# Modulated block: Hyena convolutions, bidirectional SSD scan, MLP, final norm

A Trainium2 kernel in Tile, and a series of changes to it. Each change is traced through the code, then its result is given.

The kernel streams weights from HBM, splits them into high and low `F32R` parts, and accumulates projections on TensorE in PSUM, while VectorE and ScalarE do most of the elementwise work. Around the projections it runs the Hyena filter spectra, a chunked scan over eight head pairs, two long convolutions, the gated output projection and a four-block MLP. Four late modulation vectors, `modR`, come from the generator `ada_it`: each `ada(n)` advances it n steps, and the code calls `ada` from the `CT` loop, the scan loop, `fill_x2`, the `wo_tile` loop and `up`. Tiles come from tagged pools, among them 21 slots of `b4` and a single PSUM slot of `pada`. Order between engines follows from the recorded accesses of each tile, and a tile waiting for a slot waits for the release of an earlier tile of its tag.

## The inputs

The reference program's inputs, by name, type and shape:

~~~text
x: float32 [1, 256, 2048]
c: float32 [1, 2048]
ctx: float32 [1, 256, 2048]
c_ctx: float32 [2048]
w_ada: float32 [1, 2048, 12288]
b_ada: float32 [1, 12288]
norm1_w: float32 [1, 2048]
w_in: float32 [1, 2048, 5664]
hy_conv_w: float32 [1, 3, 3072]
hy_conv_b: float32 [1, 3072]
filt_w1: float32 [1, 33, 64]
filt_b1: float32 [1, 64]
filt_freq: float32 [1, 64]
filt_w2: float32 [1, 64, 64]
filt_b2: float32 [1, 64]
filt_w3: float32 [1, 64, 4096]
hy_bias: float32 [1, 2, 1024]
hy_norm_w: float32 [1, 1024]
ssd_conv_w: float32 [1, 3, 1536]
ssd_conv_b: float32 [1, 1536]
dt_bias: float32 [1, 2, 16]
a_log: float32 [1, 2, 16]
ssd_d: float32 [1, 16]
ssd_norm_w: float32 [1, 1024]
w_out: float32 [1, 2048, 2048]
norm2_w: float32 [1, 2048]
w_mlp1: float32 [1, 2048, 8192]
w_mlp2: float32 [1, 8192, 2048]
final_norm_w: float32 [2048]
~~~

## The kernel

This version passes the check below.

~~~python
import math
import numpy as np
import concourse.bass as bass
import concourse.bacc as bacc
import concourse.tile as tile
from concourse import mybir
from concourse.bass_utils import run_bass_kernel_spmd
F32 = mybir.dt.float32
F32R = mybir.dt.float32r
AF = mybir.ActivationFunctionType
ALU = mybir.AluOpType
D = 2048
L = 256
KT = 16
EPS = 1e-6
MAGIC = 12582912.0
PC = {}
_off = 0
for _n, _w in (("bada", 96), ("n1w", 16), ("n2w", 16), ("fnw", 16), ("hcw", 72), ("hcb", 24), ("scw", 36),
               ("scb", 12), ("hyb", 16), ("hnw", 8), ("ssd", 8), ("snw", 8), ("c", 16), ("cc", 16)):
    PC[_n] = (_off, _w)
    _off += _w
NPC = _off
CS = {}
_off = 0
for _n, _w in (("ident", 128), ("ones", 128), ("tle", 128), ("tge", 128), ("ugt", 128), ("ult", 128),
               ("fc", 256), ("fs", 256), ("gc", 256), ("gs", 256), ("sel4", 4), ("sel2", 4), ("sel64", 32),
               ("strip", 63)):
    CS[_n] = (_off, _w)
    _off += _w
NCS = _off
def shape_constants():
    a = np.zeros((128, NCS), np.float64)
    def put(name, v):
        o, w = CS[name]
        a[:v.shape[0], o:o + w] = v
    i = np.arange(128)
    put("ident", np.eye(128))
    put("ones", np.ones((128, 128)))
    put("tle", i[:, None] <= i[None, :])
    put("tge", i[:, None] >= i[None, :])
    put("ugt", i[:, None] > i[None, :])
    put("ult", i[:, None] < i[None, :])
    w = 2 * np.pi * (i + 0.5) / 512
    n = 2 * i[None, :] + np.arange(2)[:, None]
    ang = n[:, :, None] * w[None, None, :]
    put("fc", np.concatenate([np.cos(ang[0]), np.cos(ang[1])], axis=1))
    put("fs", np.concatenate([np.sin(ang[0]), np.sin(ang[1])], axis=1))
    put("gc", np.concatenate([np.cos(ang[0]).T, np.cos(ang[1]).T], axis=1) / 256)
    put("gs", np.concatenate([np.sin(ang[0]).T, np.sin(ang[1]).T], axis=1) / 256)
    s4 = np.zeros((128, 4))
    for v, r in enumerate((0, 32, 1, 33)):
        s4[r, v] = 1
        s4[r + 64, v] = 1
    put("sel4", s4)
    s2 = np.zeros((128, 4))
    for j in range(4):
        s2[32 * j, j] = 1
    put("sel2", s2)
    s6 = np.zeros((128, 32))
    for r in range(64):
        s6[r, r % 32] = 1
    put("sel64", s6)
    st = np.zeros((128, 63))
    st[:, 31] = 1
    put("strip", st)
    cst = a.astype(np.float32)
    f32 = np.float32
    t = np.linspace(0.0, 1.0, L, dtype=f32)
    wv = (f32(2.0 * math.pi) * np.arange(L, dtype=f32) / f32(L)).astype(f32)
    f = np.linspace(1e-4, 15, 16, dtype=f32)
    fw = (f[None, :] * wv[:, None]).astype(f32).astype(np.float64)
    feats = np.concatenate([t[:, None], np.cos(fw), -np.sin(fw)], axis=1)
    order = np.concatenate([np.arange(0, L, 2), np.arange(1, L, 2)])
    featsT = np.ascontiguousarray(feats[order].T.astype(f32))
    dl = np.abs(np.linspace(math.log(1e-2) / 1.5, math.log(1e-2) / 0.3, 1024, dtype=f32)).astype(np.float64)
    env = np.exp(-t.astype(np.float64)[:, None] * dl[None, :])[order]
    env = np.ascontiguousarray(env.reshape(2, 128, 1024).astype(f32))
    return cst, featsT, env
NB4 = 21
BOOST = 400
LATE = 2000
ADA = (0, 0, 1, 0)
AR = (5, 4, 2, 1, 2)
def build(tc, A, out, mark=lambda s: None):
    nc = tc.nc
    V, S, G, T = nc.vector, nc.scalar, nc.gpsimd, nc.tensor
    pools = []
    def pool(**kw):
        p = tc.tile_pool(**kw)
        pools.append(p)
        return p.__enter__()
    cn = pool(name="cn", bufs=1)
    wp = pool(name="wp", bufs=1)
    bp = pool(name="bp", bufs=1)
    tp = pool(name="tp", bufs=1)
    pp = pool(name="pp", bufs=1, space=bass.MemoryType.PSUM)
    def mk(p, name, cols, bufs, dt=F32):
        def f(d=dt):
            return p.tile([128, cols], d, name=name, tag=name, bufs=bufs)
        return f
    raw = mk(wp, "raw", 2048, 3)
    hl = mk(wp, "hl", 1024, 6, F32R)
    ra = mk(wp, "ra", 1024, 2)
    b4 = mk(bp, "b4", 1024, NB4)
    t2 = mk(tp, "t2", 512, 8)
    t1 = mk(tp, "t1", 256, 4)
    g1 = mk(tp, "g1", 256, 3)
    psum = mk(pp, "ps", 512, 4)
    pgemm = mk(pp, "pg", 512, 3)
    pada = mk(pp, "pa", 512, 1)
    xc = [bp.tile([128, 1024], F32, name=f"xc{i}") for i in range(8)]
    def mm(o, l, r, start, stop):
        T.matmul(o, l, r, start=start, stop=stop)
    def split(src, cols=1024):
        h, l = hl(), hl()
        with tc.high_priority(BOOST):
            S.copy(h[:, :cols], src)
            V.tensor_sub(l[:, :cols], src, h[:, :cols])
        return h, l
    def b4split(src):
        hi, lo = b4(F32R), b4(F32R)
        S.copy(hi, src)
        V.tensor_sub(lo, src, hi)
        return hi, lo
    def sl4(tiles, i):
        return tiles[i // 4][:, 256 * (i % 4):256 * (i % 4) + 256]
    mark('parameters and constants')
    pc = cn.tile([128, NPC], F32, name="pc")
    nc.sync.dma_start(pc, A["pcols"])
    fpt = b4()
    fp = fpt[:, 0:195]
    ft = fpt[0:33, 256:512]
    nc.sync.dma_start(fp[0:33, 0:64], A["filt_w1"])
    nc.sync.dma_start(fp[0:64, 64:192], A["filt_w2"])
    nc.sync.dma_start(fp[:, 192:195], A["filtp"])
    nc.sync.dma_start(ft, A["featsT"])
    cst = cn.tile([128, NCS], F32, name="cst")
    nc.sync.dma_start(cst, A["cst"])
    rep = cn.tile([128, 64], F32, name="rep")
    nc.sync.dma_start(rep, A["rep"])
    fw3 = []
    for o in range(2):
        fw3.append(b4())
        nc.sync.dma_start(fw3[o], A["filt_w3"][o])
    env = []
    for par in range(2):
        env.append(b4())
        nc.sync.dma_start(env[par], A["env"][par])
    xq, cq = xc[0:4], xc[4:8]
    for src, tiles in (("xT", xq), ("cT", cq)):
        for q in range(4):
            nc.sync.dma_start(tiles[q], A[src][:, 1024 * q:1024 * q + 1024])
    def P(name, i, n=1):
        o = PC[name][0] + i
        return pc[:, o:o + n]
    def C(name, lo=0, hi=None):
        o, w = CS[name]
        return cst[:, o + lo:o + (w if hi is None else hi)]
    mark('silu(c), silu(c_ctx) as stat')
    csT = cn.tile([128, KT, 32], F32, name="csT")
    G.memset(csT, 0.0)
    th = cn.tile([128, 32], F32, name="th")
    hc = cn.tile([128, 32], F32, name="hc")
    V.tensor_scalar(hc, P("c", 0, 32), 0.5, None, op0=ALU.mult)
    S.activation(th, P("c", 0, 32), AF.Tanh, scale=0.5)
    for j in range(2):
        V.scalar_tensor_tensor(csT[:, :, j], th[:, 16 * j:16 * j + 16], 1.0, hc[:, 16 * j:16 * j + 16],
                               op0=ALU.add, op1=ALU.mult)
    sw = cn.tile([128, 48], F32, name="sw")
    V.tensor_scalar(sw, pc[:, PC["scw"][0]:PC["scw"][0] + 48], 0.5, None, op0=ALU.mult)
    def rstd_of(ss, rows, n):
        v, s, r = t1()[:rows], t1()[:rows], t1()[:rows]
        V.tensor_scalar(v, ss, 1.0 / n, EPS, op0=ALU.mult, op1=ALU.add)
        S.activation(s, v, AF.Sqrt)
        V.reciprocal(r, s)
        V.tensor_mul(s, v, r)
        V.tensor_mul(s, s, r)
        V.tensor_scalar(s, s, -0.5, 1.5, op0=ALU.mult, op1=ALU.add)
        V.tensor_mul(r, r, s)
        return r
    def colsum(chunks, pt):
        ps = pt()
        V.memset(ps, 0.0) if len(chunks) < 4 else None
        n = len(chunks[0])
        for i in range(n):
            for j, ch in enumerate(chunks):
                mm(ps[32 * j:32 * j + 32, :], C("ones", 0, 32), ch[i], i == 0, i == n - 1)
        return columns(ps, pt)
    def columns(ps, pt, sel="sel2"):
        ev = tp.tile([128, 512], F32, name="ev", tag="ev", bufs=1) if pt is pada else t2()
        S.copy(ev, ps)
        po = pt()[:, :16]
        for m in range(4):
            mm(po[:, 4 * m:4 * m + 4], ev[:, 128 * m:128 * m + 128], C(sel), True, True)
        return po, ev
    mark('hyena filters and their spec')
    def sine_layer(ps, bcol, o):
        n = ps.shape[0]
        u, k, r = t1()[0:n], t1()[0:n], t1()[0:n]
        V.tensor_scalar(u, ps, bcol, fp[0:n, 193:194], op0=ALU.add, op1=ALU.mult)
        V.tensor_scalar(k, u, 1.0 / (2 * math.pi), MAGIC, op0=ALU.mult, op1=ALU.add)
        V.tensor_scalar(k, k, MAGIC, None, op0=ALU.subtract)
        V.scalar_tensor_tensor(r, k, -6.28125, u, op0=ALU.mult, op1=ALU.add)
        V.scalar_tensor_tensor(r, k, -(2 * math.pi - 6.28125), r, op0=ALU.mult, op1=ALU.add)
        V.tensor_scalar(r, r, 3.1415925, -3.1415925, op0=ALU.min, op1=ALU.max)
        S.activation(o, r, AF.Sin)
    hdt = b4()
    hd1, hdS, hdD = hdt[0:64, 0:256], hdt[:, 256:512], hdt[:, 512:768]
    ps = psum()[0:64, 0:256]
    mm(ps, fp[0:33, 0:64], ft, True, True)
    sine_layer(ps, fp[0:64, 192:193], hd1)
    ps = psum()[:, 0:256]
    mm(ps, fp[0:64, 64:192], hd1, True, True)
    sine_layer(ps, fp[:, 194:195], hdS)
    V.memset(hdS[64:128, 0:1], 0.0)
    V.tensor_copy(hdD[0:64], hdS[0:64])
    V.tensor_scalar(hdD[64:128], hdS[64:128], -1.0, None, op0=ALU.mult)
    def norm_in(tiles):
        acc = None
        for q in range(4):
            sq = b4()
            S.activation(sq, tiles[q], AF.Square)
            if acc is None:
                acc = sq
            else:
                G.tensor_add(acc, acc, sq)
        ps = pgemm()[:, :256]
        for k in range(4):
            mm(ps, C("ones"), acc[:, 256 * k:256 * k + 256], k == 0, k == 3)
        r = rstd_of(ps, 128, D)
        for q in range(4):
            v = tiles[q].rearrange("p (k t) -> p k t", k=4)
            V.tensor_mul(v, v, r.unsqueeze(1).broadcast_to([128, 4, 256]))
    KP, KM, HS = {}, {}, {}
    absum = []
    for o in range(2):
        for hf in range(2):
            fsl = slice(512 * hf, 512 * hf + 512)
            hs, hd = b4(), b4()
            HS[o, hf] = (hs, hd)
            am = t2()
            absum.append([am])
            for par in range(2):
                psl = slice(512 * par, 512 * par + 512)
                tl = slice(128 * par, 128 * par + 128)
                for dst, w in ((hs, hdS), (hd, hdD)):
                    ps = psum()
                    mm(ps, w[:, tl], fw3[o][:, fsl], True, True)
                    V.tensor_mul(dst[:, psl], ps, env[par][:, fsl])
                a, b = t2(), am if par == 0 else t2()
                S.activation(a, hs[:, psl], AF.Abs)
                S.activation(b, hd[:, psl], AF.Abs)
                V.tensor_tensor(b, a, b, op=ALU.max)
                if par == 1:
                    G.tensor_add(am, am, b)
        norm_in((xq, cq)[o])
    hyr = t2()
    nc.sync.dma_start(hyr, A["hyrow"])
    rn = cn.tile([128, 16], F32, name="rn")
    po, rows = colsum(absum, psum)
    V.scalar_tensor_tensor(rows, rows, EPS, hyr, op0=ALU.add, op1=ALU.mult)
    V.tensor_scalar(rn, po.rearrange("p (m j) -> p j m", j=4), EPS, None, op0=ALU.add)
    V.reciprocal(rn, rn)
    for o in range(2):
        for hf in range(2):
            kp, km = b4(), b4()
            KP[o, hf], KM[o, hf] = kp, km
            j = 2 * o + hf
            for half, (src, F) in enumerate(zip(HS[o, hf], ("fc", "fs"))):
                pe, po = psum(), psum()
                mm(pe, C(F, 0, 128), src[:, 0:512], True, half == 1)
                if half == 0:
                    mm(pe, C("sel2", j, j + 1).broadcast_to([128, 128]), rows, False, True)
                mm(po, C(F, 128, 256), src[:, 512:1024], True, True)
                e = t2()
                S.copy(e, po)
                V.tensor_add(kp[:, 512 * half:512 * half + 512], pe, e)
                V.tensor_sub(km[:, 512 * half:512 * half + 512], pe, e)
    mark('modulation, h, and the proje')
    modL = cn.tile([128, 2, KT], F32, name="modL")
    modC = cn.tile([128, 2, KT], F32, name="modC")
    hL_ = []
    NS = 10
    dacc = cn.tile([64, 512], F32, name="dacc")
    dw = t2()
    nc.sync.dma_start(dw, A["wD"])
    ut = {}
    def unit_acc(u):
        s = (u + 2) % 10
        if s // 2 not in ut:
            ut[s // 2] = (xc[0], xc[4])[s // 2] if s < 4 else b4()
        return ut[s // 2][:, 512 * (s % 2):512 * (s % 2) + 512]
    def ada_first(q):
        pa = pada()
        for k2 in range(8):
            w = raw()
            with tc.high_priority(BOOST if q else 0):
                nc.sync.dma_start(w, A["ada1"][q, k2])
                for k in range(2):
                    kt = 2 * k2 + k
                    for ch in range(2):
                        j = 2 * k + ch
                        mm(pa[32 * j:32 * j + 32, :], csT[:, kt, :],
                           w[:, 1024 * k + 512 * ch:1024 * k + 512 * ch + 512], k2 == 0, k2 == 7)
            yield pa
    nxt = ada_first(0)
    for q in range(4):
        for pa in nxt:
            pass
        nxt = ada_first(q + 1) if q < 3 else iter(())
        po, _ = columns(pa, pada, "sel4")
        sl = slice(4 * q, 4 * q + 4)
        pv = po.rearrange("p (m v) -> p v m", v=4)
        for v, mod in ((2, modC), (0, modL)):
            V.tensor_add(mod[:, 0, sl], pv[:, v], P("bada", 4 * q, 4))
            V.tensor_add(mod[:, 1, sl], pv[:, v + 1], P("bada", 16 + 4 * q, 4))
            V.scalar_tensor_tensor(mod[:, 1, sl], mod[:, 1, sl], 1.0, P("n1w", 4 * q, 4), op0=ALU.add, op1=ALU.mult)
        hq = {}
        for nm, tiles, mod in (("C", cq, modC), ("L", xq, modL)):
            x = tiles[q]
            for k in range(4):
                kt = 4 * q + k
                xs = x[:, 256 * k:256 * k + 256]
                V.tensor_scalar(xs, xs, mod[:, 1, kt:kt + 1], mod[:, 0, kt:kt + 1], op0=ALU.mult, op1=ALU.add)
            hq[nm] = b4split(x)
        hL_.append(hq["L"])
        dh = tp.tile([128, 4, 128], F32R, name="dh", tag="dh", bufs=1)
        G.memset(dh.bitcast(F32), 0.0)
        dv = dw[:, 128 * q:128 * q + 128].rearrange("p (k c) -> p k c", k=4)
        S.copy(dh[:, :, 0:32], dv)
        V.tensor_sub(dh[:, :, 32:64], dv, dh[:, :, 0:32])
        ps = pgemm()
        for ci, nm in enumerate("CL"):
            hi, lo = hq[nm]
            o = ps[:, 256 * ci:256 * ci + 256]
            for k in range(4):
                rs = slice(256 * k, 256 * k + 256)
                mm(o, dh[:, k], hi[:, rs], k == 0, False)
                mm(o, dh[:, k], lo[:, rs], False, k == 3)
        if q == 0:
            S.copy(dacc, ps[0:64])
        else:
            V.tensor_add(dacc, ps[0:64], dacc)
        for g in range(5):
            w = ra()
            nc.sync.dma_start(w, A["wS"][q][:, 1024 * g:1024 * g + 1024])
            wh, wl = split(w)
            for uu in range(2):
                u = 2 * g + uu
                ps = pgemm()
                for ci, nm in enumerate("CL"):
                    hi, lo = hq[nm]
                    o = ps[:, 256 * ci:256 * ci + 256]
                    for k in range(4):
                        ws = slice(512 * uu + 128 * k, 512 * uu + 128 * k + 128)
                        rs = slice(256 * k, 256 * k + 256)
                        mm(o, wh[:, ws], hi[:, rs], k == 0, False)
                        mm(o, wh[:, ws], lo[:, rs], False, False)
                        mm(o, wl[:, ws], hi[:, rs], False, k == 3)
                if q == 0:
                    S.copy(unit_acc(u), ps)
                else:
                    V.tensor_add(unit_acc(u), ps, unit_acc(u))
            for _ in range(2):
                pa = next(nxt, None) or pa
    mark('a raw tile of 16 blocks of w')
    def gemm16(dram, blocks):
        w = raw()
        with tc.high_priority(BOOST):
            nc.sync.dma_start(w, dram)
        for hf in range(2):
            wh, wl = split(w[:, 1024 * hf:1024 * hf + 1024])
            for i in range(8):
                o, (hi, lo), st, sp = blocks[8 * hf + i]
                ws = slice(128 * i, 128 * i + 128)
                mm(o, wh[:, ws], hi, st, False)
                mm(o, wh[:, ws], lo, False, False)
                mm(o, wl[:, ws], hi, False, sp)
    def part(parts, k):
        hi, lo = parts[k // 4]
        s = slice(256 * (k % 4), 256 * (k % 4) + 256)
        return hi[:, s], lo[:, s]
    def unit(dram, parts):
        ps = pgemm()[:, :256]
        gemm16(dram, [(ps, part(parts, k), k == 0, k == 15) for k in range(16)])
        return ps
    mark('the other modulation vectors')
    modR = cn.tile([128, 4, KT], F32, name="modR")
    def finish(v, po, j0, nj):
        d = modR[:, v].rearrange("p (j m) -> p j m", j=4)[:, j0:j0 + nj]
        V.tensor_add(d, po.rearrange("p (m j) -> p j m", j=4)[:, 0:nj],
                     P("bada", 32 + 16 * v, 16).rearrange("p (j m) -> p j m", j=4)[:, j0:j0 + nj])
        if v == 2:
            V.scalar_tensor_tensor(d, d, 1.0, P("n2w", 0, 16).rearrange("p (j m) -> p j m", j=4)[:, j0:j0 + nj],
                                   op0=ALU.add, op1=ALU.mult)
    def ada_vector(v):
        for h in range(2):
            acc = b4()
            for kt in range(KT):
                w = ra()
                nc.sync.dma_start(w, A["ada2"][v, kt][:, 1024 * h:1024 * h + 1024])
                c = csT[:, kt, 0:1]
                if kt == 0:
                    V.tensor_scalar(acc, w, c, None, op0=ALU.mult)
                else:
                    V.scalar_tensor_tensor(acc, w, c, acc, op0=ALU.mult, op1=ALU.add)
                yield
            finish(v, colsum([[acc[:, 0:512]], [acc[:, 512:1024]]], pada)[0], 2 * h, 2)
    def ada_tensor(v):
        ps = pada()
        for kt in range(KT):
            for h in range(2):
                w = ra()
                nc.sync.dma_start(w, A["ada2"][v, kt][:, 1024 * h:1024 * h + 1024])
                for j in range(2):
                    jj = 2 * h + j
                    mm(ps[32 * jj:32 * jj + 32, :], csT[:, kt, :], w[:, 512 * j:512 * j + 512], kt == 0, kt == 15)
                yield
        finish(v, columns(ps, pada)[0], 0, 4)
    def ada_all():
        for v, e in enumerate(ADA):
            yield from (ada_tensor if e else ada_vector)(v)
    ada_it = ada_all()
    def ada(n):
        p = tc.cur_priority
        tc.cur_priority = p + LATE
        for _ in range(n):
            next(ada_it, None)
        tc.cur_priority = p
    mark('centred convolution of three')
    def taps(y, src, w0, w2, rw):
        a = y.rearrange("p (r t) -> p r t", t=rw)
        b = src.rearrange("p (r t) -> p r t", t=rw)
        V.scalar_tensor_tensor(a[:, :, 1:], b[:, :, :rw - 1], w0, a[:, :, 1:], op0=ALU.mult, op1=ALU.add)
        V.scalar_tensor_tensor(a[:, :, :rw - 1], b[:, :, 1:], w2, a[:, :, :rw - 1], op0=ALU.mult, op1=ALU.add)
    def conv_silu(u, acc, o=None):
        y, tt = t2(), t2()
        S.activation(y, acc, AF.Identity, bias=sw[:, 36 + u:37 + u], scale=sw[:, 12 + u:13 + u])
        w0, w2 = sw[:, u:u + 1], sw[:, 24 + u:25 + u]
        taps(y[:, :256], acc[:, :256], w0, w2, 256)
        taps(y[:, 256:], acc[:, 256:], w0, w2, 64)
        S.activation(tt, y, AF.Tanh)
        o = y if o is None else o
        V.scalar_tensor_tensor(o, tt, 1.0, y, op0=ALU.add, op1=ALU.mult)
        return o
    mark('dt of all four chunks, token')
    dtt = cn.tile([128, 4, 32], F32, name="dtt")
    da = cn.tile([128, 4, 32], F32, name="da")
    neg = cn.tile([128, 32], F32, name="neg")
    S.activation(neg, rep[:, 32:64], AF.Exp)
    ps = psum()[:, :128]
    for c in range(4):
        mm(ps[:, 32 * c:32 * c + 32], dacc[:, 128 * c:128 * c + 128], C("sel64")[0:64], True, True)
    spt = [t2(), t2()]
    v, e, s, u2 = [spt[0][:, 128 * i:128 * i + 128] for i in range(4)]
    pl = spt[1][:, 0:128]
    V.tensor_add(v.rearrange("p (c h) -> p c h", c=4), ps.rearrange("p (c h) -> p c h", c=4),
                 rep[:, 0:32].unsqueeze(1).broadcast_to([128, 4, 32]))
    S.activation(e, v, AF.Abs)
    S.activation(e, e, AF.Exp, scale=-1.0)
    V.tensor_scalar(s, e, 2.0, None, op0=ALU.add)
    V.reciprocal(s, s)
    V.tensor_mul(s, s, e)
    V.tensor_mul(u2, s, s)
    V.tensor_scalar(pl, u2, 2.0 / 17, 2.0 / 15, op0=ALU.mult, op1=ALU.add)
    for n in (13, 11, 9, 7, 5, 3, 1):
        V.tensor_mul(pl, pl, u2)
        V.tensor_scalar(pl, pl, 2.0 / n, None, op0=ALU.add)
    V.tensor_mul(pl, pl, s)
    dtf = dtt.rearrange("p c h -> p (c h)")
    V.scalar_tensor_tensor(dtf, v, 0.0, pl, op0=ALU.max, op1=ALU.add)
    V.scalar_tensor_tensor(da, dtt, -1.0, neg.unsqueeze(1).broadcast_to([128, 4, 32]), op0=ALU.mult, op1=ALU.mult)
    mark('decays: exp of sums of da, e')
    ps = psum()[:, :192]
    f, b = slice(0, 16), slice(16, 32)
    def dsum(col, n, terms):
        for i, (m, r) in enumerate(terms):
            mm(ps[:, col:col + n], C(m), r, i == 0, i == len(terms) - 1)
    dsum(0, 32, [("tle", da[:, 2:4, f])])
    dsum(32, 32, [("tge", da[:, 2:4, b])])
    dsum(64, 16, [("ugt", da[:, 2, f])])
    dsum(80, 16, [("ugt", da[:, 0, f]), ("ones", da[:, 1, f])])
    dsum(96, 16, [("ugt", da[:, 1, f])])
    dsum(112, 16, [("ult", da[:, 0, b])])
    dsum(128, 16, [("ult", da[:, 1, b]), ("ones", da[:, 0, b])])
    dsum(144, 16, [("ult", da[:, 3, b])])
    dsum(160, 16, [("ones", da[:, 2, f])])
    dsum(176, 16, [("ones", da[:, 3, b])])
    ex = cn.tile([128, 192], F32, name="ex")
    S.activation(ex, ps, AF.Exp)
    wst = cn.tile([128, 6, 16], F32, name="wst")
    V.tensor_mul(wst[:, 0], ex[:, 64:80], dtt[:, 2, f])
    V.tensor_mul(wst[:, 1:3], ex[:, 80:112].rearrange("p (c h) -> p c h", c=2), dtt[:, 0:2, f])
    V.tensor_mul(wst[:, 3:5], ex[:, 112:144].rearrange("p (c h) -> p c h", c=2), dtt[:, 0:2, b])
    V.tensor_mul(wst[:, 5], ex[:, 144:160], dtt[:, 3, b])
    mark('B of both streams, C of the ')
    BT = [b4(), b4()]
    for g in range(2):
        bt = conv_silu(8 + g, unit_acc(8 + g), BT[g][:, 0:512])
        ps = psum()
        for c in range(4):
            T.transpose(ps[:, 128 * c:128 * c + 128], bt[:, 128 * c:128 * c + 128], C("ident"))
        S.copy(BT[g][:, 512:1024], ps)
    CT = cn.tile([128, 512], F32, name="CT").rearrange("p (g t) -> p g t", g=2)
    for g in range(2):
        ps = unit(A["wL"][g], hL_)
        u = 10 + g
        y, tt = g1(), g1()
        S.activation(y, ps, AF.Identity, bias=sw[:, 36 + u:37 + u], scale=sw[:, 12 + u:13 + u])
        taps(y, ps, sw[:, u:u + 1], sw[:, 24 + u:25 + u], 64)
        S.activation(tt, y, AF.Tanh)
        V.scalar_tensor_tensor(CT[:, g], tt, 1.0, y, op0=ALU.add, op1=ALU.mult)
        ada(AR[0])
    CBf, CBb = [cn.tile([128, 512], F32, name=f"CB{i}") for i in range(2)]
    ps = psum()
    for c in range(2):
        for g in range(2):
            mm(ps[:, 256 * c + 128 * g:256 * c + 128 * g + 128],
               BT[g][:, 256 + 128 * c:384 + 128 * c], CT[:, g, 128 * c:128 * c + 128], True, True)
    pv = ps.rearrange("p (x l) -> p x l", x=4)
    for dst, m in ((CBf, "tle"), (CBb, "tge")):
        V.tensor_mul(dst.rearrange("p (x l) -> p x l", x=4), pv, C(m).unsqueeze(1).broadcast_to([128, 4, 128]))
    CBv = [x.rearrange("p (c g l) -> p c g l", c=2, g=2) for x in (CBf, CBb)]
    mark('the scan, two heads at a tim')
    yS = [xc[0], xc[4]]
    def scan_unit(i):
        g = i // 4
        h2 = slice(2 * i, 2 * i + 2)
        xs = conv_silu(i, unit_acc(i))
        E = []
        for d in range(2):
            R = t2()
            G.tensor_tensor(R.rearrange("p (c h l) -> p c h l", c=2, h=2),
                            C("tle" if d == 0 else "tge").unsqueeze(1).unsqueeze(1).broadcast_to([128, 2, 2, 128]),
                            da[:, 2:4, 16 * d + 2 * i:16 * d + 2 * i + 2].unsqueeze(3).broadcast_to([128, 2, 2, 128]),
                            op=ALU.mult)
            ps = psum()
            mm(ps, C("ugt" if d == 0 else "ult"), R, True, True)
            S.activation(R, ps, AF.Exp)
            for c in range(2):
                for h in range(2):
                    hs = slice(256 * c + 128 * h, 256 * c + 128 * h + 128)
                    dc = 16 * d + 2 * i + h
                    V.scalar_tensor_tensor(R[:, hs], R[:, hs], dtt[:, 2 + c, dc:dc + 1], CBv[d][:, c, g],
                                           op0=ALU.mult, op1=ALU.mult)
            E.append(R)
        V.tensor_add(E[0], E[0], E[1])
        Gt = E[0]
        pt = psum()
        for n, c in enumerate((2, 0, 1, 3)):
            T.transpose(pt[:, 128 * n:128 * n + 128], xs[:, 128 * c:128 * c + 128], C("ident"))
        xt = t1()
        S.copy(xt.rearrange("p (c f) -> p c f", c=2),
               pt.rearrange("p (c f) -> p c f", c=4)[:, 0::3])
        xw = [t2(), t2()]
        for d in range(2):
            V.tensor_mul(xw[d][:, 0:384].rearrange("p (c h f) -> p c h f", c=3, h=2),
                         pt[:, 128 * d:128 * d + 384].rearrange("p (c h f) -> p c h f", c=3, h=2),
                         wst[:, 3 * d:3 * d + 3, h2].unsqueeze(3).broadcast_to([128, 3, 2, 64]))
        pS = psum()
        Bt = BT[g][:, 512:1024]
        def st(col, terms):
            for n, (c, w) in enumerate(terms):
                mm(pS[:, col:col + 128], Bt[:, 128 * c:128 * c + 128], w, n == 0, n == len(terms) - 1)
        st(0, [(0, xw[0][:, 128:256]), (1, xw[0][:, 256:384])])
        st(384, [(0, xw[1][:, 0:128]), (1, xw[1][:, 128:256])])
        st(256, [(2, xw[0][:, 0:128])])
        st(128, [(3, xw[1][:, 256:384])])
        Sx = t2()
        pS2 = pS.rearrange("p (c f) -> p c f", c=4)
        S.copy(Sx.rearrange("p (c f) -> p c f", c=4)[:, 0::3], pS2[:, 0::3])
        for d, (src, add) in enumerate(((0, 256), (384, 128))):
            for h in range(2):
                o = slice(add + 64 * h, add + 64 * h + 64)
                V.scalar_tensor_tensor(Sx[:, o], Sx[:, src + 64 * h:src + 64 * h + 64],
                                       ex[:, 160 + 16 * d + 2 * i + h:161 + 16 * d + 2 * i + h], pS[:, o],
                                       op0=ALU.mult, op1=ALU.add)
        po = psum()
        yo = t2()
        for c in range(2):
            mm(po[:, 256 * c:256 * c + 256], CT[:, g, 128 * c:128 * c + 128], Sx[:, 256 * c:256 * c + 256], True, True)
            V.tensor_mul(yo[:, 256 * c:256 * c + 256].rearrange("p (d h f) -> p d h f", d=2, h=2),
                         po[:, 256 * c:256 * c + 256].rearrange("p (d h f) -> p d h f", d=2, h=2),
                         ex[:, 0:64].rearrange("p (d c h) -> p d c h", d=2, c=2)[:, :, c, h2]
                         .unsqueeze(3).broadcast_to([128, 2, 2, 64]))
        yp = psum()
        for c in range(2):
            o = yp[:, 128 * c:128 * c + 128]
            for d in range(2):
                mm(o, yo[:, 256 * c + 128 * d:256 * c + 128 * d + 128], C("ident"), d == 0, False)
            for h in range(2):
                mm(o[64 * h:64 * h + 64], xt[:, 128 * c + 64 * h:128 * c + 64 * h + 64],
                   Gt[:, 256 * c + 128 * h:256 * c + 128 * h + 128], False, True)
        V.scalar_tensor_tensor(sl4(yS, i), xs[:, 256:512], P("ssd", i), yp[:, 0:256], op0=ALU.mult, op1=ALU.add)
    def hy_unit(j, dst):
        ps = unit(A["wL"][2 + j], hL_)
        S.activation(dst, ps, AF.Identity, bias=P("hcb", j), scale=P("hcw", 24 + j))
        taps(dst, ps, P("hcw", j), P("hcw", 48 + j), 64)
    vT, x1, x2 = [xc[1], xc[5]], [xc[2], xc[6]], [xc[3], xc[7]]
    for i in range(8):
        scan_unit(i)
        for n in (2 * i, 2 * i + 1):
            hy_unit(n, sl4(vT if n < 8 else x1, n % 8))
            ada(AR[1])
    mark('long convolution of one orde')
    def long_conv(o, z, gate, filler):
        for hf in range(2):
            zt = b4()
            for par in range(2):
                ps = psum()
                for i in range(4):
                    T.transpose(ps[:, 128 * i:128 * i + 128],
                                z[hf].rearrange("p (k t r) -> p k t r", k=4, r=2)[:, i, :, par], C("ident"))
                S.copy(zt[:, 512 * par:512 * par + 512], ps)
            ZP, ZM = b4(), b4()
            for h, F in enumerate(("fc", "fs")):
                pe, po = psum(), psum()
                mm(pe, C(F, 0, 128), zt[:, 0:512], True, True)
                mm(po, C(F, 128, 256), zt[:, 512:1024], True, True)
                e = t2()
                S.copy(e, po)
                sl = slice(512 * h, 512 * h + 512)
                V.tensor_add(ZP[:, sl], pe, e)
                V.tensor_sub(ZM[:, sl], pe, e)
            filler()
            res = []
            for Z, K in ((ZP, KP[o, hf]), (ZM, KM[o, hf])):
                a, m = b4(), t2()
                V.tensor_mul(a[:, 0:512], Z[:, 0:512], K[:, 0:512])
                V.tensor_mul(m, Z[:, 512:1024], K[:, 512:1024])
                V.tensor_sub(a[:, 0:512], a[:, 0:512], m)
                m = t2()
                V.tensor_mul(a[:, 512:1024], Z[:, 0:512], K[:, 512:1024])
                V.tensor_mul(m, Z[:, 512:1024], K[:, 0:512])
                V.tensor_add(a[:, 512:1024], a[:, 512:1024], m)
                res.append(a)
            pev, pod = ZP, ZM
            V.tensor_add(pev, res[0], res[1])
            V.tensor_sub(pod, res[0], res[1])
            for i2 in range(2):
                ps = psum()
                for ii in range(2):
                    i = 2 * i2 + ii
                    for par, src in enumerate((pev, pod)):
                        oo = ps[:, 256 * ii + 128 * par:256 * ii + 128 * par + 128]
                        mm(oo, src[:, 128 * i:128 * i + 128], C("gc", 128 * par, 128 * par + 128), True, False)
                        mm(oo, src[:, 512 + 128 * i:512 + 128 * i + 128], C("gs", 128 * par, 128 * par + 128), False, True)
                for ii in range(2):
                    i = 4 * hf + 2 * i2 + ii
                    gv = sl4(gate, i).rearrange("p (t r) -> p r t", r=2)
                    V.scalar_tensor_tensor(gv, ps[:, 256 * ii:256 * ii + 256].rearrange("p (r t) -> p r t", r=2),
                                           rn[:, 8 * o + i:8 * o + i + 1], gv, op0=ALU.mult, op1=ALU.mult)
            filler()
    def fill_x2():
        for _ in range(2):
            n = next(x2_it)
            hy_unit(16 + n, sl4(x2, n))
            ada(AR[2])
    x2_it = iter(range(8))
    long_conv(0, vT, x1, fill_x2)
    mark('gate, norm and split of the ')
    ySp = []
    z_it = iter(range(8))
    pz = []
    def z_unit():
        i = next(z_it)
        ps = unit(A["wL"][26 + i], hL_)
        tt, sq = g1(), g1()
        S.activation(tt, ps, AF.Tanh, scale=0.5)
        V.scalar_tensor_tensor(tt, tt, 1.0, ps, op0=ALU.add, op1=ALU.mult)
        yl = sl4(yS, i)
        V.scalar_tensor_tensor(yl, tt, 0.5, yl, op0=ALU.mult, op1=ALU.mult)
        S.activation(sq, yl, AF.Square)
        if i % 4 == 0:
            pz.append(pada()[:, :256])
        mm(pz[-1], C("ones"), sq, i % 4 == 0, i % 4 == 3)
        if i % 4 == 3:
            r = rstd_of(pz[-1], 128, 512)
            for k in range(i - 3, i + 1):
                V.scalar_tensor_tensor(sl4(yS, k), sl4(yS, k), P("snw", k), r, op0=ALU.mult, op1=ALU.mult)
            ySp.append(b4split(yS[i // 4]))
    def fill_z():
        z_unit()
        z_unit()
    long_conv(1, x1, x2, fill_z)
    mark('output projection and gated ')
    xr = []
    def wo_tile(phase, j, parts):
        pss = pgemm()
        if phase == 0 and j % 2 == 0:
            xr.append(b4())
            nc.sync.dma_start(xr[-1], A["xT"][:, 512 * j:512 * j + 1024])
        gemm16(A["wO"][phase, j], [(pss[:, 256 * (n // 8):256 * (n // 8) + 256], part(parts, n % 8), n % 8 == 0,
                                    n % 8 == 7) for n in range(16)])
        for n in range(2):
            i = 2 * j + n
            xl = sl4(xr, i)
            V.scalar_tensor_tensor(xl, pss[:, 256 * n:256 * n + 256], modR[:, 0, i:i + 1], xl, op0=ALU.mult, op1=ALU.add)
            if phase == 1:
                sumsq(i)
    ss = cn.tile([128, 256], F32, name="ss")
    def sumsq(i):
        if i == 0:
            S.activation(ss, sl4(xr, i), AF.Square)
        else:
            sq = g1()
            S.activation(sq, sl4(xr, i), AF.Square)
            V.tensor_add(ss, ss, sq)
    mark('norm and split of the long c')
    pn = pada()[0:32, 0:256]
    for i in range(8):
        sq = t1()
        S.activation(sq, sl4(x2, i), AF.Square)
        mm(pn, C("strip", 31 - i, 63 - i), sq, i == 0, i == 7)
    rh = rstd_of(pn, 32, 128)
    yHp = []
    for hf in range(2):
        for i4 in range(4):
            i = 4 * hf + i4
            ps = psum()[:, :256]
            mm(ps, C("ident", i, i + 1)[0:32].broadcast_to([32, 128]), rh, True, True)
            V.scalar_tensor_tensor(sl4(x2, i), sl4(x2, i), P("hnw", i), ps, op0=ALU.mult, op1=ALU.mult)
        yHp.append(b4split(x2[hf]))
    for phase in range(2):
        for j in range(8):
            wo_tile(phase, j, (ySp, yHp)[phase])
            ada(AR[3])
    ada(AR[4])
    def rstd_all():
        ps = psum()[:, :256]
        mm(ps, C("ones"), ss, True, True)
        return rstd_of(ps, 128, D)
    r = rstd_all()
    h2 = []
    for q in range(4):
        h = b4()
        for k in range(4):
            i = 4 * q + k
            hv = h[:, 256 * k:256 * k + 256]
            V.scalar_tensor_tensor(hv, sl4(xr, i), modR[:, 2, i:i + 1], r, op0=ALU.mult, op1=ALU.mult)
            S.activation(hv, hv, AF.Identity, bias=modR[:, 1, i:i + 1])
        h2.append(b4split(h))
    mark('MLP, 2048 hidden channels at')
    hid = {}
    def up(blk):
        for q in range(4):
            h = b4()
            for k in range(4):
                u = 4 * q + k
                ps = unit(A["w1"][16 * blk + u], h2)
                hv = h[:, 256 * k:256 * k + 256]
                S.activation(hv, ps, AF.Relu)
                V.tensor_mul(hv, hv, hv)
                ada(2)
            hid[blk, q] = b4split(h)
    def down(blk):
        parts = [hid[blk, q] for q in range(4)]
        for i in range(16):
            ps = unit(A["w2"][16 * blk + i], parts)
            xl = sl4(xr, i)
            V.scalar_tensor_tensor(xl, ps, modR[:, 3, i:i + 1], xl, op0=ALU.mult, op1=ALU.add)
            if blk == 3:
                sumsq(i)
    for blk in range(4):
        up(blk)
        if blk == 0:
            ada(200)
        down(blk)
    r = rstd_all()
    ov = out.rearrange("(k p) t -> p k t", p=128)
    for q in range(4):
        for k in range(4):
            i = 4 * q + k
            xl = sl4(xr, i)
            V.scalar_tensor_tensor(xl, xl, P("fnw", i), r, op0=ALU.mult, op1=ALU.mult)
        nc.sync.dma_start(ov[:, 4 * q:4 * q + 4, :], xr[q].rearrange("p (k t) -> p k t", k=4))
    for p in reversed(pools):
        p.__exit__(None, None, None)
def pack(inp):
    a = {k: np.asarray(v) for k, v in inp.items()}
    def col(v):
        return v.reshape(-1, 128).T
    def tok(x):
        return np.ascontiguousarray(x.T.reshape(16, 128, 256).transpose(1, 0, 2).reshape(128, 4096))
    def rep64(v):
        return np.broadcast_to(v[:, None], (v.shape[0], 64)).reshape(-1)
    r = {}
    r["xT"] = tok(a["x"][0])
    r["cT"] = tok(a["ctx"][0])
    cols = [col(a["b_ada"][0]), col(a["norm1_w"][0]), col(a["norm2_w"][0]), col(a["final_norm_w"]),
            col(a["hy_conv_w"][0].reshape(-1)), col(a["hy_conv_b"][0]), col(a["ssd_conv_w"][0].reshape(-1)),
            col(a["ssd_conv_b"][0]), col(a["hy_bias"][0].reshape(-1)), col(a["hy_norm_w"][0]),
            col(rep64(a["ssd_d"][0])), col(a["ssd_norm_w"][0]), col(a["c"][0]), col(a["c_ctx"])]
    r["pcols"] = np.ascontiguousarray(np.concatenate(cols, axis=1))
    rp = np.concatenate([a["dt_bias"][0].reshape(-1), a["a_log"][0].reshape(-1)])
    r["rep"] = np.ascontiguousarray(np.broadcast_to(rp[None, :], (128, 64)))
    r["cst"], r["featsT"], r["env"] = shape_constants()
    r["filt_w1"] = np.ascontiguousarray(a["filt_w1"][0])
    r["filt_w2"] = np.ascontiguousarray(np.concatenate([a["filt_w2"][0], a["filt_w2"][0]], axis=1))
    fpc = np.stack([a["filt_b1"][0], a["filt_freq"][0], a["filt_b2"][0]], axis=1)
    r["filtp"] = np.ascontiguousarray(np.concatenate([fpc, fpc], axis=0))
    r["filt_w3"] = np.ascontiguousarray(a["filt_w3"][0].reshape(64, 2, 2, 1024).transpose(1, 2, 0, 3).reshape(2, 128, 1024))
    r["hyrow"] = np.ascontiguousarray(np.broadcast_to(
        a["hy_bias"][0].reshape(4, 1, 512), (4, 32, 512)).reshape(128, 512))
    wa = a["w_ada"][0]
    r["ada1"] = np.ascontiguousarray(
        wa[:, :4096].reshape(8, 2, 128, 2, 4, 512).transpose(4, 0, 2, 1, 3, 5).reshape(4, 8, 128, 2048))
    r["ada2"] = np.ascontiguousarray(wa[:, 4096:].reshape(16, 128, 4, 2048).transpose(2, 0, 1, 3))
    wi = a["w_in"][0]
    w4 = wi[:, 3072:4352].reshape(4, 4, 128, 10, 128).transpose(0, 2, 3, 1, 4).reshape(4, 128, 5120)
    r["wS"] = np.ascontiguousarray(w4)
    r["wD"] = np.ascontiguousarray(wi[:, 4608:4640].reshape(16, 128, 32).transpose(1, 0, 2).reshape(128, 512))
    def units(w):
        k, n = w.shape
        return w.reshape(k // 128, 128, n // 128, 128).transpose(2, 1, 0, 3).reshape(n // 128, 128, k)
    r["wL"] = np.ascontiguousarray(np.concatenate(
        [units(wi[:, 4352:4608]), units(wi[:, 0:3072]), units(wi[:, 4640:5664])], axis=0))
    wo = a["w_out"][0]
    r["wO"] = np.ascontiguousarray(np.stack(
        [units(wo[lo:lo + 1024]).reshape(8, 2, 128, 1024).transpose(0, 2, 1, 3).reshape(8, 128, 2048)
         for lo in (1024, 0)]))
    r["w1"] = np.ascontiguousarray(units(a["w_mlp1"][0]))
    w2 = a["w_mlp2"][0]
    r["w2"] = np.ascontiguousarray(np.concatenate([units(w2[2048 * b:2048 * b + 2048]) for b in range(4)], axis=0))
    return r
def program(arrays, mark=None):
    nc = bacc.Bacc("TRN2", target_bir_lowering=False, num_devices=1,
                   dynamic_dma_scratch_size=1024)
    aps = {}
    for name, v in arrays.items():
        aps[name] = nc.dram_tensor(f"in_{name}_dram", v.shape, mybir.dt.from_np(v.dtype), kind="ExternalInput").ap()
    out = nc.dram_tensor("out_0_dram", (D, L), F32, kind="ExternalOutput").ap()
    with tile.TileContext(nc) as tc:
        build(tc, aps, out, *([] if mark is None else [lambda s: mark(nc, s)]))
    return nc
def kernel(**inputs):
    arrays = pack(inputs)
    nc = program(arrays)
    r = run_bass_kernel_spmd(nc, [{f"in_{k}_dram": v for k, v in arrays.items()}], core_ids=[0])
    y = r.results[0]["out_0_dram"]
    return np.ascontiguousarray(y.T).reshape(1, L, D)
~~~

## The check

Each version is built for the chip and then run in the instruction-level simulator with its race detector on. The run must end, and the outputs must be finite and agree with the reference within bounds. A version can fail by a data race (a PSUM bank conflict among them), a semaphore race, a deadlock, NaN or inf, wrong values, a read of memory that it has not written, or a refusal by the build. The simulator fills memory that was never written with NaN and refuses most reads of bytes that still belong to an earlier tile. Tile gives a tile its slot at its first write; tiles of one tag take their slots in the order in which the code first writes them, while other ready work may be reordered; a deadlock over slots is found when the kernel is built.

## Change 1, to the kernel above

~~~diff
--- before.py
+++ after.py
@@ -79,9 +79,9 @@
     return cst, featsT, env
 NB4 = 21
 BOOST = 400
-LATE = 2000
-ADA = (0, 0, 1, 0)
-AR = (5, 4, 2, 1, 2)
+LATE = 0
+ADA = (0, 1, 1, 0)
+AR = (4, 3, 3, 1, 2)
 def build(tc, A, out, mark=lambda s: None):
     nc = tc.nc
     V, S, G, T = nc.vector, nc.scalar, nc.gpsimd, nc.tensor
~~~

The change sets `LATE` to 0, moves vector 1 from `ada_vector` to `ada_tensor`, and paces the `ada` steps with `AR = (4, 3, 3, 1, 2)`. Two things are to be checked: whether `finish` has written `modR[:, 1]` and `modR[:, 2]` before the `h2` loop reads them, and whether no `ada_tensor` accumulator still holds the one `pada` slot when `z_unit` asks for it.

Both generators yield 32 times per vector, and the last `finish` of each runs on the next call: 33, 65, 97, 129. In code order `ada` is called 2 × 4, 16 × 3 and 8 × 3 times, making 80, then 16 × 1 in the `wo_tile` loop, making 96, then `ada(AR[4])` makes 97 and 98. Call 65, inside `long_conv(0, vT, x1, fill_x2)`, completes `modR[:, 1]`, and call 97 writes all 16 columns of `modR[:, 2]`. The `h2` loop stands after both, so its reads depend on those writes.

At call 80 vector 2 has emitted 16 of its 32 steps, so its `ps` does hold `pada` when `z_unit` first writes `pz`, and that matmul waits. The last access of `ps` is `S.copy(ev, ps)` in call 97. Ahead of it stand 16 `ra` loads, their 32 matmuls on `csT`, and the `ev` slot that vector 1 has given back. None of these reads `pz`, `ySp` or `xr`, so they are free to run while `pz` waits. The new `po` comes after `pz` and `pn` in write order, and the copy does not need it. The slot returns, and no circle forms.

Verdict: it passes the check.

Result: the version passed the check.

## Change 2, to the kernel above

~~~diff
--- before.py
+++ after.py
@@ -80,8 +80,8 @@
 NB4 = 21
 BOOST = 400
 LATE = 2000
-ADA = (0, 0, 1, 0)
-AR = (5, 4, 2, 1, 2)
+ADA = (1, 1, 0, 0)
+AR = (3, 3, 3, 1, 2)
 def build(tc, A, out, mark=lambda s: None):
     nc = tc.nc
     V, S, G, T = nc.vector, nc.scalar, nc.gpsimd, nc.tensor
~~~

The change swaps `ADA` so that vectors 0 and 1 use `ada_tensor` and vectors 2 and 3 use `ada_vector`, and sets `AR` to `(3, 3, 3, 1, 2)`, with `LATE` kept at 2000. Two things are to be checked: whether the deferred `ada_tensor` tiles can take and release the `pada` slot ahead of `pz` and `pn`, and whether the `acc` tiles fit among the `NB4` slots of `b4` through `long_conv`.

The `ada` calls before `long_conv(1, x1, x2, fill_z)` number 2 × 3 + 16 × 3 + 8 × 3 = 78. Each vector has 32 yields, so vectors 0 and 1 end in `finish` at calls 33 and 65, and both accumulators are written and read ahead of `pz` and `pn`; `LATE` changes priority alone. The first `acc` starts at call 65, as half `hf` 0 of `long_conv(0, ...)` ends. Half 1 then needs 8 `hL_`, 6 `KP`/`KM`, 5 local tiles and `acc`, 20 of 21 slots. Neither place breaks.

The count goes on with 16 calls in the `wo_tile` loop and 2 in `ada(AR[4])`: 96. Vector 2 owns calls 65 to 96, half `h` 0 up to 80 and half 1 from 81. Call 81 ran `finish` for columns 0 to 7. Call 96 stops at the yield of `kt` 15 in half 1, and its `finish` runs only on call 97, inside `up(0)`.

The `h2` loop stands before `up(0)` and reads `modR[:, 2, i:i+1]` for all 16 `i`. At `i` = 8 no earlier line has written that column, so no dependency holds the read back. It takes unwritten SBUF bytes, and a chip would scale by garbage.

Verdict: it reads memory that it has not written, or goes out of bounds.

Result: the version read memory that it had not written, or went out of bounds.

~~~text
RuntimeError: Attempt to read data for sbuf tensor modR_1965 (id: 213) accessed memory that's uninitialized
~~~

## Change 3, on top of change 1

~~~diff
--- before.py
+++ after.py
@@ -80,8 +80,8 @@
 NB4 = 21
 BOOST = 400
 LATE = 0
-ADA = (0, 1, 1, 0)
-AR = (4, 3, 3, 1, 2)
+ADA = (2, 2, 2, 0)
+AR = (4, 4, 2, 1, 2)
 def build(tc, A, out, mark=lambda s: None):
     nc = tc.nc
     V, S, G, T = nc.vector, nc.scalar, nc.gpsimd, nc.tensor
@@ -394,7 +394,7 @@
         if v == 2:
             V.scalar_tensor_tensor(d, d, 1.0, P("n2w", 0, 16).rearrange("p (j m) -> p j m", j=4)[:, j0:j0 + nj],
                                    op0=ALU.add, op1=ALU.mult)
-    def ada_vector(v):
+    def ada_vector(v, E):
         for h in range(2):
             acc = b4()
             for kt in range(KT):
@@ -402,9 +402,9 @@
                 nc.sync.dma_start(w, A["ada2"][v, kt][:, 1024 * h:1024 * h + 1024])
                 c = csT[:, kt, 0:1]
                 if kt == 0:
-                    V.tensor_scalar(acc, w, c, None, op0=ALU.mult)
+                    E.tensor_scalar(acc, w, c, None, op0=ALU.mult)
                 else:
-                    V.scalar_tensor_tensor(acc, w, c, acc, op0=ALU.mult, op1=ALU.add)
+                    E.scalar_tensor_tensor(acc, w, c, acc, op0=ALU.mult, op1=ALU.add)
                 yield
             finish(v, colsum([[acc[:, 0:512]], [acc[:, 512:1024]]], pada)[0], 2 * h, 2)
     def ada_tensor(v):
@@ -420,7 +420,7 @@
         finish(v, columns(ps, pada)[0], 0, 4)
     def ada_all():
         for v, e in enumerate(ADA):
-            yield from (ada_tensor if e else ada_vector)(v)
+            yield from ada_tensor(v) if e == 1 else ada_vector(v, G if e == 2 else V)
     ada_it = ada_all()
     def ada(n):
         p = tc.cur_priority
~~~

The change gives `ada_vector` an engine argument, runs vectors 0 to 2 on `nc.gpsimd` and vector 3 on `nc.vector`, and sets `AR` to `(4, 4, 2, 1, 2)`. Two things are to be checked: whether GpSimd accepts `scalar_tensor_tensor` with the operands `w`, `c` and `acc`, and whether `finish` for vector 2 is emitted before the `h2` loop reads `modR[:, 2]`.

`ADA = (2, 2, 2, 0)` makes `ada_all` call `ada_vector(v, G if e == 2 else V)` with `G`, which is `nc.gpsimd`, for vectors 0 to 2. The first `ada(AR[0])`, at `g` = 0 of the `CT` loop, advances the generator four steps. Step 1 has `kt == 0` and emits `E.tensor_scalar(acc, w, c, None, op0=ALU.mult)`. Step 2 has `kt` = 1 and emits `E.scalar_tensor_tensor(acc, w, c, acc, op0=ALU.mult, op1=ALU.add)` on `G`. That instruction, with two tensors and the pointer scalar `c`, exists for the Vector engine alone; the version this one starts from issued it through `V`, as does every other `scalar_tensor_tensor` in the kernel. The shapes of `w`, `c` and `acc` play no part, since the engine itself is illegal. The build refuses the instruction when it is created.

The pacing would have held. Calls number 2 × 4 + 16 × 4 + 8 × 2 = 88 before the `wo_tile` loop and 106 before the `h2` loop, and vector 2, with 32 yields after 64, is finished at call 97. The build never reaches that line: it stops at the second of the first four steps.

Verdict: the build refuses it.

Result: the version was refused by the build.

~~~text
ValueError: I-2127: Engine Pool is invalid for TensorScalarPtr instruction. Must be DVE. A scalar_tensor_tensor runs only on the Vector engine (DVE), and the compiler refuses the program. Use nc.vector.scalar_tensor_tensor
  line 514, in build: ada(AR[0])
  line 429, in ada: next(ada_it, None)
  line 423, in ada_all: yield from ada_tensor(v) if e == 1 else ada_vector(v, G if e == 2 else V)
  line 407, in ada_vector: E.scalar_tensor_tensor(acc, w, c, acc, op0=ALU.mult, op1=ALU.add)
~~~

## Change 4, on top of change 1

~~~diff
--- before.py
+++ after.py
@@ -79,7 +79,7 @@
     return cst, featsT, env
 NB4 = 21
 BOOST = 400
-LATE = 0
+LATE = 2000
 ADA = (0, 1, 1, 0)
 AR = (4, 3, 3, 1, 2)
 def build(tc, A, out, mark=lambda s: None):
~~~

The change raises `LATE` from 0 to 2000, so instructions emitted inside `ada` get a later scheduling priority, while `ADA` and `AR` stay as they are. Two things are to be checked: whether the first writes of `pada` and `b4` tiles can still proceed in code order with the `ada` work deferred, and whether every reader of `modR` still waits for the deferred `finish`.

`ada` raises `tc.cur_priority` only while it emits, so emission order, recorded accesses and the order of first writes stay as they were. On `pada`, vector 2's `ps` is first written at call 65 and `pz` after call 80 (2 × 4 + 16 × 3 + 8 × 3). `pz` waits for steps 81 to 96 and `S.copy(ev, ps)` of call 97; these need `ra`, `csT` and `ev`, never `pz`, so late priority cannot block them. On `b4`, vector 0's first `acc` meets 8 `KP`/`KM`, 8 `hL_`, 2 `BT` and 3 `unit_acc` tiles, all 21 slots. The tile of units 2 and 3 frees after `scan_unit(3)`, which reads no `acc`. The last `acc` ends at call 129, emitted in unit 15 of `up(0)`, before the final `b4split(h)` needs its slot. Both tags advance.

With 32 yields per vector, the last `finish` of each is emitted at calls 33, 65, 97 and 129. `wo_tile` reads `modR[:, 0]` after call 80, the `h2` loop reads vectors 1 and 2 after call 98, and `down(0)` reads `modR[:, 3]` after call 130. Each read follows its write in code and depends on it, whatever the priority.

Verdict: it passes the check.

Result: the version passed the check.

## Change 5, on top of change 1

~~~diff
--- before.py
+++ after.py
@@ -80,8 +80,8 @@
 NB4 = 21
 BOOST = 400
 LATE = 0
-ADA = (0, 1, 1, 0)
-AR = (4, 3, 3, 1, 2)
+ADA = (1, 1, 0, 0)
+AR = (3, 3, 3, 1, 4)
 def build(tc, A, out, mark=lambda s: None):
     nc = tc.nc
     V, S, G, T = nc.vector, nc.scalar, nc.gpsimd, nc.tensor
~~~

The change moves vector 0 to `ada_tensor` and vector 2 to `ada_vector`, and sets `AR` to `(3, 3, 3, 1, 4)`, with `LATE` still 0. Two things are to be checked: whether the last `acc` of `ada_vector` gives back its `b4` slot before `up` needs all `NB4` slots, and whether `pada` is free of any `ada_tensor` accumulator when `z_unit` and `pn` first write it.

`ada` has made 2 × 3 + 16 × 3 + 8 × 3 = 78 calls before `long_conv(1, x1, x2, fill_z)`, 94 after the `wo_tile` loop and 98 after `ada(AR[4])`. With 32 yields per vector, vector 3 starts at call 97, and its second `acc` lives from call 113 to the `colsum` of call 129. `up(0)` makes two calls per unit, so call 129 falls in unit 15, ahead of `hid[blk, q] = b4split(h)` for `q` = 3. At that split `b4` holds 4 `xr`, 8 `h2` parts, 6 `hid` parts, `h` and `acc`: 20. `hi` takes slot 21 and `lo` needs the slot of `acc`. The readers of `acc` are already emitted and use `ra`, `csT` and `pada`, no `hid` tile, so the slot returns.

Vectors 0 and 1 accumulate in `pada` from calls 1 and 33, and `finish` closes them at calls 33 and 65, both inside the 78. `z_unit` and `pn` then wait only for accesses that stand earlier. Vector 2 sums in `b4`; its `colsum` tiles come at calls 81 and 97, after `pn`. Call 97 lies within `ada(AR[4])`, so `modR[:, 2]` is whole before the `h2` loop reads it.

Verdict: it passes the check.

Result: the version passed the check.
